# A change to a kernel

A Trainium2 kernel in Tile. Each change is traced through the code before it is run; then its result is given, and at the end why.

## The inputs

From the reference program:

~~~python
D_MODEL = 1024
BATCH = 1
SEQ = 1024
DEPTH = 2
A_HEADS = 4
A_DK = 64
A_DV = 128
B_HEADS = 4
B_DK = 128
B_DV = 128
B_CONV = 5
C_WIDTH = 512
C_CONV = 31
D_HEADS = 8
D_DH = 64
D_GROUPS = ((128, 1), (512, 4), (2048, 16))
REL_BUCKETS = 32
REL_MAX_DIST = 1024
CHUNK = 64
EPS = 1e-6
NEG = -1e30
MIX_EVEN = A_HEADS * A_DV + B_HEADS * B_DV
MIX_ODD = C_WIDTH + D_HEADS * D_DH
B_QKV = B_HEADS * (2 * B_DK + B_DV)
EVEN_SPLITS = (A_HEADS * A_DK, A_HEADS * A_DK, A_HEADS * A_DV, A_HEADS * A_DV, 4 * A_HEADS, B_QKV, 4 * B_HEADS, MIX_EVEN)
ODD_SPLITS = (C_WIDTH, C_WIDTH, D_HEADS * D_DH, D_HEADS * D_DH, D_HEADS * D_DH, MIX_ODD)
EVEN_IN = sum(EVEN_SPLITS)
ODD_IN = sum(ODD_SPLITS)
N_EVEN = (DEPTH + 1) // 2
N_ODD = DEPTH // 2
kernel_name = 'bidir_hybrid_mlstm_gdn_conformer_dilated'
_drawn_inputs = setup_inputs
def setup_inputs(seed: int = 0) -> dict:
    key = jax.random.key(seed)
    ks = jax.random.split(key, 24)
    f32 = jnp.float32
    def nrm(k, shape, sd):
        return jax.random.normal(k, shape, f32) * sd
    forget_b = jnp.linspace(3.0, 6.0, A_HEADS, dtype=f32)
    m_gate_b = jnp.concatenate([nrm(ks[6], (N_EVEN, 2, A_HEADS), 0.1), forget_b + nrm(ks[7], (N_EVEN, 2, A_HEADS), 0.1)], axis=1)
    dt = jnp.exp(jax.random.uniform(ks[8], (N_EVEN, 2, B_HEADS), f32, math.log(1e-3), math.log(1e-1)))
    dt_bias = dt + jnp.log(-jnp.expm1(-dt))
    a_log = jnp.log(jax.random.uniform(ks[9], (N_EVEN, 2, B_HEADS), f32, 1.0, 16.0))
    return {
        'x': nrm(ks[0], (BATCH, SEQ, D_MODEL), 1.0),
        'c': nrm(ks[1], (BATCH, D_MODEL), 1.0),
        'norm_g': 1.0 + nrm(ks[2], (DEPTH, D_MODEL), 0.02),
        'ada_w': nrm(ks[3], (DEPTH, D_MODEL, 3 * D_MODEL), D_MODEL ** -0.5),
        'ada_b': nrm(ks[4], (DEPTH, 3 * D_MODEL), 0.02),
        'ev_w_in': nrm(ks[5], (N_EVEN, D_MODEL, EVEN_IN), D_MODEL ** -0.5),
        'ev_m_gate_b': m_gate_b,
        'ev_dn_dt_bias': dt_bias,
        'ev_dn_a_log': a_log,
        'ev_dn_conv_w': nrm(ks[10], (N_EVEN, B_CONV, B_QKV), B_CONV ** -0.5),
        'ev_m_norm_g': 1.0 + nrm(ks[11], (N_EVEN, A_HEADS * A_DV), 0.02),
        'ev_dn_norm_g': 1.0 + nrm(ks[12], (N_EVEN, B_HEADS * B_DV), 0.02),
        'ev_w_out': nrm(ks[13], (N_EVEN, MIX_EVEN, D_MODEL), MIX_EVEN ** -0.5),
        'od_w_in': nrm(ks[14], (N_ODD, D_MODEL, ODD_IN), D_MODEL ** -0.5),
        'od_dw_w': nrm(ks[15], (N_ODD, C_CONV, C_WIDTH), C_CONV ** -0.5),
        'od_dw_b': nrm(ks[16], (N_ODD, C_WIDTH), 0.02),
        'od_ln_g': 1.0 + nrm(ks[17], (N_ODD, C_WIDTH), 0.02),
        'od_ln_b': nrm(ks[18], (N_ODD, C_WIDTH), 0.02),
        'od_w_out': nrm(ks[19], (N_ODD, MIX_ODD, D_MODEL), MIX_ODD ** -0.5),
        'rel_bias': nrm(ks[20], (REL_BUCKETS, D_HEADS), 0.5),
        'final_g': 1.0 + nrm(ks[21], (D_MODEL,), 0.02),
    }
def setup_inputs(seed=0):
    import zlib
    import numpy as np
    out = dict(_drawn_inputs(seed))
    spreads = {}
    factors = {'norm_g': 3.313,
     'ev_m_norm_g': 8.0,
     'ev_dn_norm_g': 8.0,
     'od_dw_b': 8.0,
     'od_ln_g': 8.0,
     'od_ln_b': 8.0,
     'final_g': 2.746}
    for name, (base, spread) in spreads.items():
        noise = np.random.default_rng([zlib.crc32(name.encode()), seed]).standard_normal(out[name].shape)
        drawn = base * np.exp(spread * noise) if base else spread * noise
        out[name] = jnp.asarray(drawn.astype(out[name].dtype))
    for name, factor in factors.items():
        out[name] = (out[name] * factor).astype(out[name].dtype)
    return out
~~~

## The kernel

This version passes the check below. Parts that the changes do not touch are left out, as marked.

~~~python
from contextlib import ExitStack
import numpy as np
import concourse.bass as bass
import concourse.tile as tile
from concourse import mybir
from concourse.masks import make_identity
from concourse._compat import with_exitstack
F32 = mybir.dt.float32
F32R = mybir.dt.float32r
AF = mybir.ActivationFunctionType
ALU = mybir.AluOpType
AX = mybir.AxisListType
PSUM = bass.MemoryType.PSUM
DRAM = bass.MemoryType.DRAM
P = 128
T = 1024
D = 1024
KT = 8
NCH = 8
# ... lines 20 to 28 left out
def consts():
    sel = np.zeros((P, 2), np.float32)
    for r in range(P):
        if r % 32 < 4:
            sel[r, 0] = 1.0
        elif r % 32 < 8:
            sel[r, 1] = 1.0
# ... lines 36 to 38 left out
    onehot = (t5_bucket(rel)[None, :] == np.arange(32)[:, None]).astype(np.float32)
    times = np.concatenate([(np.abs(r1) <= 64).astype(np.int64), (np.abs(r2) <= 64).astype(np.int64) + (r2 % 4 == 0)])
    seen = np.where(times == 0, 1e30, -np.log(np.maximum(times, 1).astype(np.float64))).astype(np.float32)[None, :]
    return {"sel": sel, "onehot": onehot, "seen": seen}
# ... lines 43 to 50 stand in the diff
    cst = pool("cst", 1)
    pg = pool("pg", 1)
    wk = pool("wk", 2)
    dr = pool("dr", 1, DRAM)
    psi = pool("psi", 2, PSUM)
    psw_s = ExitStack()
    psw = psw_s.enter_context(tc.tile_pool(name="psw", bufs=6, space=PSUM))
    def right(name, bufs):
        st = ExitStack()
        return st, st.enter_context(tc.tile_pool(name=name, bufs=bufs, side="right"))
    PAGES = {"h": 16, "a": 8, "k": 4, "b": 3}
    def page(name, shape=(P, T), dt=F32, tag="b"):
        return pg.tile(list(shape), dt, tag=tag, name=name, bufs=PAGES[tag])
    BANKS = {"t": 1, "A": 2, "B": 2, "C": 1}
    banks = {}
    def bank(name, shape=(P, 512), tag="t"):
        if not banks:
            return psw.tile(list(shape), F32, tag="w", name=name)
        return banks["pool"].tile(list(shape), F32, tag=tag, name=name, bufs=BANKS[tag])
    def ibank(name, shape=(P, 512)):
        return psi.tile(list(shape), F32, tag="in", name=name)
    def f(ap):
        return ap.bitcast(F32)
    def low():
        return tc.high_priority(-100000)
    def behind(ins, first):
        tc.add_manual_dep(ins, first.name, mybir.DependencyInfo(mybir.DependencyClass.NoSync, mybir.DependencyReason.DATA),
# ... lines 78 to 81 left out
    def nm(s):
        uid[0] += 1
        return f"{s}_{uid[0]}"
    def htile(name):
        return wk.tile([P, 512], F32, tag="h", name=nm(name), bufs=3)
    def half(hf):
        return slice(hf * 512, hf * 512 + 512)
    def mm(o, l, r, s, e):
        return nc.tensor.matmul(o, lhsT=l, rhs=r, start=s, stop=e).ins
# ... lines 91 to 97 left out
    def powh(dst, src, n, pos=False):
        nc.gpsimd.tensor_tensor(out=dst, in0=src, in1=expo[:, 1 if pos else 0, 0:n], op=ALU.pow)
    def tr(o, i):
        k = i.shape[0]
        nc.tensor.transpose(o, i, ident[:k, :k])
# ... lines 103 to 115 left out
    def load_ada(c0, tag):
        r = []
        for k2 in range(2):
            shape = [P, 4, 256]
            t_ = page(nm("ada"), shape, tag=tag) if tag else pst.tile(shape, F32, tag="ada", name=nm("ada"), bufs=6)
            nc.sync.dma_start(out=t_, in_=ada_w[0, k2 * 512:k2 * 512 + 512, c0:c0 + 256].rearrange("(k p) c -> p k c", p=P))
            r.append(t_)
        return r
    vec = cst.tile([P, P], F32, name="vec")
    b_ = bank("vecps")
# ... lines 126 to 128 left out
    C_C, C_NG, C_MG, C_DG, C_DWB, C_LG, C_LB, C_AB = 0, 8, 24, 28, 32, 36, 40, 44
# ... lines 130 to 135 left out
    def ada_sum(tiles, name):
        acc = htile(name)[:, 0:256]
        for k in range(KT):
            w_ = tiles[k // 4][:, k % 4, :]
# ... lines 140 to 145 left out
        ps = bank(nm("adaps"))
# ... lines 147 to 176 left out
    def wsplit(w_ap, name):
        raw = wk.tile([P, KT, P], F32, tag="wraw", name=nm("wraw"))
        hi = wk.tile([P, KT, P], F32R, tag="whi", name=nm("whi"))
        lo = wk.tile([P, KT, P], F32R, tag="wlo", name=nm("wlo"))
# ... lines 181 to 186 left out
        nc.scalar.copy(out=hi, in_=raw)
        nc.gpsimd.tensor_tensor(out=lo, in0=raw, in1=f(hi), op=ALU.subtract)
        return hi, lo
    def prod(ps, w, hT_h, ks):
        (hi, lo), (hhi, hlo) = w, hT_h
        for k in ks:
            mm(ps, hi[:, k, :], hhi[k], k == 0, False)
            mm(ps, hi[:, k, :], hlo[k], False, False)
            pace["mm"] = mm(ps, lo[:, k, :], hhi[k], False, k == KT - 1)
    def project(w, hT, name, use):
        for hf in range(2):
            ps = ibank(nm(name))
            prod(ps, w, hT[hf], range(KT))
            use(hf, ps)
    w0 = ev_w_in[0]
    def in0(c0, name, use):
# ... lines 203 to 211 stand in the diff
    wghi = page("wghi", (P, KT, P), F32R)
    wglo = page("wglo", (P, KT, P), F32R)
    zg = page("zg", (P, KT, P))
    nc.gpsimd.memset(zg, 0.0)
    junk0 = page("junk0", tag="k")
    def scale_x(ti):
        r = token_rms(xts[ti], junk0)
        if ti < 4 or ti % 2:
            nc.scalar.mul(out=xts[ti], in_=xts[ti], mul=r)
        else:
            nc.vector.tensor_scalar(out=xts[ti], in0=xts[ti], scalar1=r, scalar2=None, op0=ALU.mult)
    for ti in range(4):
# ... lines 224 to 226 left out
            ada_cols(0, ada_sum(tiles, "ada"), b0)
# ... lines 228 to 231 left out
    nc.scalar.copy(out=wghi, in_=zg)
# ... lines 233 to 250 left out
    for ti in range(4, 8):
# ... lines 252 to 254 left out
    hT = [alloc_hT(0) for _ in range(2)]
# ... lines 256 to 261 left out
        for w_, ps in zip(group, gps[hf]):
# ... lines 263 to 266 left out
    for ti in range(4, 8):
# ... lines 268 to 277 left out
    b_ = bank("cwps")
# ... lines 279 to 292 left out
    ssq = cst.tile([P, NCH, 4], F32, name="ssq")
    ivr = cst.tile([P, NCH, 4], F32, name="ivr")
    def conv_in():
        xp = page(nm("xp"), (P, T + 4))
# ... lines 297 to 300 left out
        w_ = lambda j: cw[:, j * 12 + cidx:j * 12 + cidx + 1]
# ... lines 302 to 307 left out
        for hf in range(2):
            y_ = y[:, half(hf)]
            for j in range(5):
                t_ = y_ if j == 0 else htile("cv")
# ... lines 312 to 321 left out
    def turn(src, q, tag="t"):
        b_ = bank(nm("turn"), tag=tag)
# ... lines 324 to 338 left out
    right_a, pa = right("pa", 1)
    g_row = dr.tile([2, D], F32, name="g_row")
    def modulation():
        for l, c0 in ((0, 2048), (0, 2560), (1, 0), (1, 1024), (1, 512), (1, 1536), (1, 2048), (1, 2560)):
            acc = pa.tile([P, 512], F32, tag="macc", name=nm("macc"), bufs=1)
            for k in range(KT):
                t_ = pa.tile([P, 512], F32, tag="ada", name=nm("ada"), bufs=2)
# ... lines 346 to 370 left out
    for hf in range(2):
        nc.scalar.activation(out=Pg[:, half(hf)], in_=gps[hf][0], func=AF.Identity, scale=gv[:, 1:2], bias=gv[:, 5:6])
    xps = []
    for h in range(2):
        xp, use = conv_in()
        for hf in range(2):
# ... lines 377 to 383 left out
        xp, use = conv_in()
# ... lines 385 to 395 left out
        for r_, pos in zip(rst, (0, P - 1)):
# ... lines 397 to 437 left out
    def bc8(t_, r0=0):
# ... lines 439 to 448 left out
    nc.scalar.mul(out=nmu[0:8], in_=cs2[0:8], mul=-1.0)
# ... lines 450 to 468 left out
    for src, dst in ((cs1, col1), (cs2, col2)):
# ... lines 470 to 498 left out
    def dn_scales():
        nc.vector.tensor_scalar(out=ssk, in0=ssk, scalar1=4.0 * EPS, scalar2=None, op0=ALU.add)
        fl = lambda t_: t_.rearrange("p a b -> p (a b)")
# ... lines 502 to 508 left out
        nc.vector.tensor_tensor(out=ckef, in0=cc, in1=kef, op=ALU.mult)
    def decays(B_, d, ch):
        sel_mask(B_, d)
# ... lines 512 to 519 stand in the diff
        tcs = slice(ch * P, ch * P + P)
        KK = bank(nm("KK"), (P, 4, P), "B")
        for h in range(4):
            mm(KK[:, h, :], kT[h][:, tcs], kT[h][:, tcs], True, True)
        B_ = pn.tile([P, 8, P], F32, tag="N", name=nm("N"), bufs=4)
        nc.sync.dma_start(out=B_, in_=gc_d[:, tcs].rearrange("(o r) l -> o r l", o=1).to_broadcast([P, 8, P]))
        for d in range(2):
            decays(B_[:, 4 * d:4 * d + 4, :], d, ch)
            for h in range(4):
                u = 4 * d + h
# ... lines 530 to 566 stand in the diff
        in0(1552 + h * P, "dq", use)
        y = page(nm("qT"))
        conv5(xp, h, y)
        nc.sync.dma_start(out=qT_d[h], in_=y)
        for q in range(2):
            squares(turn(y, q, tags[q]), ssq, q, h)
    def dn_v(h):
        xp, use = conv_in()
        in0(2576 + h * P, "dv", use)
        y = page(nm("vT"))
        (conv5s if h in () else conv5)(xp, 8 + h, y)
        for q in range(2):
            b_ = turn(y, q)
            t_ = htile("vt")
# ... lines 581 to 587 left out
    def gate_chunk(cidx):
# ... lines 589 to 595 left out
        if cidx < 4:
            u_ = page(nm("mo"))
# ... lines 598 to 603 left out
    right_m, pm = right("pm", 1)
    right_n, pn = right("pn", 1)
    dn_scales()
    for ch in range(NCH):
        dn_system(ch)
    right_n.close()
    right_b, pb = right("pb", 1)
    NL = pb.tile([P, 64, 64], F32, name="NL")
    mq = [page(f"mq{j}", tag="a") for j in range(2)]
    mk = [page(f"mk{j}", tag="a") for j in range(2)]
    oml_d = dr.tile([NCH, P, 4, P], F32, name="oml_d")
# ... lines 615 to 617 left out
    def mlstm_weights(ch):
        tcs = slice(ch * P, ch * P + P)
        Ss = [bank(nm("S"), (P, 2, P), "A") for e in range(2)]
        for q in range(2):
            for e in range(2):
                hp = slice(e * 64, e * 64 + 64)
                mm(Ss[e][:, q, :], mk[q][hp, tcs], mq[q][hp, tcs], True, True)
        for d in range(2):
            E = etile("Em")
# ... lines 627 to 634 left out
    def mlstm_step(j):
        for d in range(2):
            ch = j if d == 0 else NCH - 1 - j
            tcs = slice(ch * P, ch * P + P)
            E = etile("E")
# ... lines 640 to 649 left out
            for q in range(2):
                for e in range(2):
                    h = 2 * q + e
                    hp = slice(e * 64, e * 64 + 64)
# ... lines 654 to 665 left out
            for h in range(4):
                o_ = om[:, h, :]
                src = pss[h % 2][:, h // 2, 0:P]
# ... lines 669 to 712 left out
        for ch in visits[0:4]:
# ... lines 714 to 718 left out
    for step, n in ((dn_q, 0), (m_q, 0), (dn_q, 1), (m_q, 1), (dn_q, 2), (m_k, 0), (dn_q, 3), (m_k, 1), (m_v, 0), (m_v, 1), (m_v, 2), (m_v, 3), (mlstm, 0), (dn_v, 0), (dn_v, 1), (dn_inverse, 0), (dn_v, 2), (dn_v, 3)):
        step(n)
    G1 = (None,None,4,6)
    for cidx, j in enumerate(G1):
# ... lines 723 to 728 stand in the diff
    right_c, pc = right("pc", 2)
    qT = []
    for h in range(4):
        qT.append(page(f"qT{h}", tag="a"))
        nc.sync.dma_start(out=qT[h], in_=qT_d[h])
    ogd = [page(f"ogd{q}", (P, 2, 4, P), tag="a") for q in range(4)]
    at_d = dr.tile([2, NCH, P, 4, P], F32, name="at_d")
    Sst = [None, None]
    seen2 = set()
    def dn_step(j):
        for d in range(2):
            ch = j if d == 0 else NCH - 1 - j
            tcs = slice(ch * P, ch * P + P)
            u8 = slice(4 * d, 4 * d + 4)
            fb, sb = slice(64 * d, 64 * d + 64), slice(64 - 64 * d, 128 - 64 * d)
            Y = pc.tile([P, 4, P], F32, tag="Y", name=nm("Y"))
# ... lines 745 to 753 stand in the diff
                mm(ps[sb, h, :], aux[fb, 1, h, :], aux[fb, 0, h, :], True, True)
            nc.scalar.copy(out=aux[sb, 0], in_=ps[sb])
            ps = bank(nm("T2"), (P, 4, 64), "C")
            for h in range(4):
                mm(ps[fb, h, :], aux[sb, 0, h, :], Y[sb, h, sb], True, True)
            nc.scalar.copy(out=Y[fb, :, sb], in_=ps[fb])
            if ch in seen2:
                B_ = etile(("E", "Em")[d])
                nc.sync.dma_start(out=B_, in_=at_d[d, ch])
            else:
                ps = bank(nm("KQ"), (P, 4, P), "t")
                for h in range(4):
                    mm(ps[:, h, :], kT[h][:, tcs], qT[h][:, tcs], True, True)
                Bs = {}
                for d_ in (d, 1 - d):
                    B_ = Bs[d_] = etile(("E", "Em")[d_])
# ... lines 770 to 772 left out
                B_ = Bs[d]
# ... lines 774 to 789 left out
            if j < NCH - 1:
                ke = pc.tile([P, 4, P], F32, tag="ke", name=nm("ke"), bufs=3)
                nc.sync.dma_start(out=ke, in_=kt_d[tcs])
                v2 = pc.tile([P, 4, P], F32, tag="v2", name=nm("v2"))
# ... lines 794 to 824 left out
    def load_wout(w, gate, tags="h" * 16):
        his, los = [], []
        for k in range(KT):
# ... lines 828 to 830 left out
            hi = page(nm("wohi"), dt=F32R, tag=tags[2 * k])
# ... lines 832 to 838 left out
        hi = wk.tile([P, KT, P], F32R, tag="whi", name=nm("mhi"))
        lo = wk.tile([P, KT, P], F32R, tag="wlo", name=nm("mlo"))
        nc.scalar.copy(out=hi[:, 0:n], in_=m)
# ... lines 842 to 845 left out
        for hf in range(2):
# ... lines 847 to 858 left out
    def mix0(ti, early=False):
# ... lines 860 to 863 left out
        src = [om, ogd[ti // 2][:, ti % 2]]
        for h in range(8):
            nc.scalar.activation(out=junk, in_=src[h // 4][:, h % 4, :], func=AF.Square, scale=128.0 ** -0.5,
                                 accum_out=ss[:, 0, h:h + 1])
# ... lines 868 to 883 left out
    x1_d = dr.tile([T, D], F32, name="x1_d")
# ... lines 885 to 887 left out
    def out0(ti, pool_, after):
# ... lines 889 to 893 left out
        def use(hf, ps):
            s_ = half(hf)
# ... lines 896 to 908 left out
    def half1(hf):
        r = []
        for ti in range(4 * hf, 4 * hf + 4):
# ... lines 912 to 916 left out
            r.append(kept[ti])
# ... lines 918 to 920 left out
    for cidx, j in zip(range(len(G1), 8), (None,None,None,3)):
        with ExitStack() if j is None else tc.issue_after(marks[j]):
            last_gate = gate_chunk(cidx)
    with tc.issue_after(last_gate):
        g0 = pc.tile([P, D], F32, name="g0", bufs=1)
        nc.sync.dma_start(out=g0, in_=g_row[0:1].to_broadcast([P, D]))
        mixed.append(mix0(3, True))
        wo = load_wout(ev_w_out[0], g0)
# ... lines 929 to 934 stand in the diff
    for ti, after in ((1, (0, 5)), (0, (6,))):
        out0(ti, pd, after)
    hT1[0] = alloc_hT(1, ("a", "k"))
    half1(0)
    for ti, after in ((5, (7,)), (6, ()), (7, ())):
# ... lines 940 to 942 left out
    hT = hT1
    oh = page("oh", (P, N1 + N23))
    nc.sync.dma_start(out=oh[0:32], in_=onehot)
    sn = page("sn", (P, N1 + N23))
    nc.sync.dma_start(out=sn[0:8], in_=seen.to_broadcast([8, N1 + N23]))
    rb = pd.tile([32, 8], F32, name="rb", bufs=1)
    nc.sync.dma_start(out=rb, in_=rel_bias)
    for a0, n in ((0, N1), (N1, N23)):
        b_ = bank(nm("rbps"))
        mm(b_[0:8, 0:n], rb, oh[0:32, a0:a0 + n], True, True)
        nc.vector.scalar_tensor_tensor(out=sn[0:8, a0:a0 + n], in0=b_[0:8, 0:n], scalar=-1.0, in1=sn[0:8, a0:a0 + n],
                                       op0=ALU.mult, op1=ALU.add)
    nb_d = dr.tile([8, N1 + N23], F32, name="nb_d")
    nc.sync.dma_start(out=nb_d, in_=sn[0:8])
    z_d = dr.tile([2, 8, P * 513], F32, name="z_d")
    for g, (a0, n) in enumerate(((0, N1), (N1, N23))):
# ... lines 959 to 964 stand in the diff
        project(wsplit(w1[:, c0:c0 + P], name), hT, name, use)
    right_e, pe = right("pe", 2)
    cw1 = pe.tile([P, 124], F32, tag="cw1", name="cw1", bufs=1)
    st = pe.tile([P, P], F32, tag="bias", name="cw1st", bufs=1)
    nc.sync.dma_start(out=st[0:124], in_=od_dw_w[0].rearrange("j (r p) -> (j r) p", p=P))
    b_ = bank("cw1ps")
    tr(b_[:, 0:124], st[0:124])
    nc.vector.tensor_scalar(out=cw1, in0=b_[:, 0:124], scalar1=0.5, scalar2=None, op0=ALU.mult)
    lnv = wk.tile([P, 4, 4], F32, tag="lnv", name="lnv", bufs=1)
    for i, (col, sc) in enumerate(((C_LG, 0.5), (C_LB, 0.5), (C_LG, 0.25), (C_LB, 0.25))):
        nc.vector.tensor_scalar(out=lnv[:, i, :], in0=vec[:, col:col + 4], scalar1=sc, scalar2=None, op0=ALU.mult)
    ones = pe.tile([P, P], F32, name="ones", bufs=1)
    nc.vector.memset(ones, 1.0 / 512.0)
    epsc = cst.tile([P, 1], F32, name="epsc")
# ... lines 979 to 987 stand in the diff
            prod(ps, wb, hT[hf], range(KT))
# ... lines 989 to 1005 stand in the diff
            s_ = half(hf)
            sm = htile("sm")
            nc.gpsimd.tensor_tensor(out=sm, in0=us[0][:, s_], in1=us[1][:, s_], op=ALU.add)
            for i in range(2, 4):
                nc.gpsimd.tensor_tensor(out=sm, in0=sm, in1=us[i][:, s_], op=ALU.add)
            sms.append(sm)
# ... lines 1012 to 1018 stand in the diff
        for hf in range(2):
            s_ = half(hf)
            sq = [htile("sq") for i in range(2)]
            for i in range(4):
                nc.scalar.activation(out=sq[min(i, 1)], in_=us[i][:, s_], func=AF.Square)
# ... lines 1024 to 1030 stand in the diff
            nc.scalar.activation(out=rs, in_=rs, func=AF.Exp, scale=-0.5)
            for i in range(4):
                u_ = us[i][:, s_]
                nc.vector.tensor_tensor(out=u_, in0=u_, in1=rs, op=ALU.mult)
                th = htile("th")
                nc.scalar.activation(out=th, in_=u_, func=AF.Tanh, scale=lnv[:, 0, i:i + 1], bias=lnv[:, 1, i:i + 1])
                nc.scalar.activation(out=u_, in_=u_, func=AF.Identity, scale=lnv[:, 2, i:i + 1], bias=lnv[:, 3, i:i + 1])
# ... lines 1038 to 1053 stand in the diff
        nc.scalar.copy(out=v1[0:64, 0:9:8, :], in_=b_[0:64, 0:2, :])
        for j0, n in ((1, 4), (5, 3)):
            b_ = ibank(nm("vps"), (P, 4, P))
            for j in range(n):
                o_ = 64 + (j0 + j - 1) * P
                tr(b_[:, j, :], vT_[:, o_:o_ + P])
            nc.scalar.copy(out=v1[:, j0:j0 + n, :], in_=b_[:, 0:n, :])
        for q in range(2):
            b_ = ibank(nm("vps"), (P, 4, P))
            for j in range(4):
# ... lines 1064 to 1100 stand in the diff
                    ks[0] = 64
                    tr(tb[0:64, 0, :], pt[:, 64:128])
                    tr(tb[:, 1, :], pt[:, 128:256])
                elif i == 7:
                    ks[1] = 64
                    tr(tb[:, 0, :], pt[:, 0:128])
                    tr(tb[0:64, 1, :], pt[:, 128:192])
                else:
                    tr(tb[:, 0, :], pt[:, 0:128])
                    tr(tb[:, 1, :], pt[:, 128:256])
                tr(tb[:, 2, :], pt[:, 256:384])
                tr(tb[:, 3, :], pt[:, 384:512])
# ... lines 1113 to 1116 left out
                    nc.vector.tensor_copy(out=PT[:, 2:4, :], in_=tb[:, 2:4, :])
                else:
                    nc.vector.tensor_copy(out=PT, in_=tb)
                for k, g, k_, v_ in ((0, 0, ks[0], v1[0:ks[0], i, hp]), (1, 0, ks[1], v1[0:ks[1], i + 1, hp]),
# ... lines 1121 to 1143 stand in the diff
            nc.vector.scalar_tensor_tensor(out=w[:, g], in0=w[:, g], scalar=0.5, in1=mlo, op0=ALU.mult, op1=ALU.mult)
# ... lines 1145 to 1158 stand in the diff
    zt_d = dr.tile([8, P, T], F32, name="zt_d")
    def zgate(j):
        g_ = page(nm("zt"))
        def use(hf, ps):
            gh = g_[:, half(hf)]
            nc.scalar.activation(out=gh, in_=ps, func=AF.Tanh, scale=0.5)
            nc.vector.scalar_tensor_tensor(out=gh, in0=gh, scalar=1.0, in1=ps, op0=ALU.add, op1=ALU.mult)
        in1(2560 + j * P, "z1", use)
        nc.sync.dma_start(out=zt_d[j], in_=g_)
    def gated(j, src):
        g_ = page(nm("zr"))
# ... lines 1170 to 1204 stand in the diff
    accs = {}
    def rows1(ti):
        return slice(ti * P, ti * P + P)
    def load_acc(ti):
        accs[ti] = page(nm("acc"), tag="a")
        nc.sync.dma_start(out=accs[ti], in_=x1_d[rows1(ti), :])
# ... lines 1211 to 1214 left out
    def add_out(ti, ms, k0):
        his, los = wo
        for hf in range(2):
            ps = ibank(nm("y"))
            s_ = half(hf)
# ... lines 1220 to 1228 left out
    for ti in range(EARLY):
# ... lines 1230 to 1233 left out
    for hf in range(2):
        s_ = half(hf)
        nc.vector.tensor_tensor(out=m7[:, s_], in0=m7[:, s_], in1=oT[:, s_], op=ALU.mult)
        nc.scalar.copy(out=m7hi[:, s_], in_=m7[:, s_])
        nc.vector.tensor_tensor(out=m7lo[:, s_], in0=m7[:, s_], in1=f(m7hi[:, s_]), op=ALU.subtract)
    for ti in range(EARLY):
# ... lines 1240 to 1243 left out
    def finish(ti):
        a_ = accs[ti]
# ... lines 1246 to 1248 left out
    for ti in range(EARLY):
# ... lines 1250 to 1260 left out
def kernel(**inputs):
# ... lines 1262 to 1267 left out
    for name in _INS + _CONSTS:
        a = given[name]
        arrays[f"in_{name}_dram"] = a
        args.append(nc.dram_tensor(f"in_{name}_dram", a.shape, mybir.dt.from_np(a.dtype), kind="ExternalInput").ap())
    for i, (shape, dtype) in enumerate(_OUTS):
        dt = mybir.dt.from_np(np.dtype(dtype))
        args.append(nc.dram_tensor(f"out_{i}_dram", shape, dt, kind="ExternalOutput").ap())
# ... lines 1275 to 1278 left out
~~~

## The check

Each version is built for the chip and then run in the instruction-level simulator with its race detector on. The run must end, and the outputs must be finite and agree with the reference within bounds. A version can fail by a data race, a semaphore race, a deadlock, NaN or inf, wrong values, a read of memory that it has not written, or a refusal by the build. The simulator fills memory that was never written with NaN and refuses most reads of bytes that still belong to an earlier tile. Tile gives a tile its slot at its first write; tiles of one tag take their slots in the order in which the code first writes them, while other ready work may be reordered; a deadlock over slots is found when the kernel is built. The race detector takes semaphore waits and drains, with what follows from them, as order. Queue order serves between TensorE's matmuls and transposes, except in the row-tile case below; on another engine it does not order a compute instruction's write after an earlier compute instruction's read, whatever the distance. It also counts as data races, when nothing orders them, two engines on one PSUM bank and 32-partition quadrant, reads included; two matmuls from different row tiles of one tiling mode into one bank and quadrant; and two Pool instructions in which different Q7 cores both read or both write the same 16 partitions, the cores being counted from each operand's start partition. A wait on an engine's compute instruction covers its earlier compute instructions. Most reads of SBUF or PSUM bytes last written under another tensor's name are refused, padding included.

## Change 1, to the kernel above

~~~diff
--- before.py
+++ after.py
@@ -43,8 +43,9 @@
 @with_exitstack
 def trunk(ctx, tc, x, c, norm_g, ada_w, ada_b, ev_w_in, ev_m_gate_b, ev_dn_dt_bias, ev_dn_a_log,
           ev_dn_conv_w, ev_m_norm_g, ev_dn_norm_g, ev_w_out, od_w_in, od_dw_w, od_dw_b, od_ln_g,
-          od_ln_b, od_w_out, rel_bias, final_g, sel, onehot, seen, out):
+          od_ln_b, od_w_out, rel_bias, final_g, sel, onehot, seen, out, dbg=None, upto=99):
     nc = tc.nc
+    dbg = dbg or {}
     def pool(name, bufs, space=None):
         kw = {"space": space} if space is not None else {}
         return ctx.enter_context(tc.tile_pool(name=name, bufs=bufs, **kw))
@@ -203,9 +204,9 @@
         project(wsplit(w0[:, c0:c0 + P], name), hT, name, use)
     ada = [[]]
     for i in range(2):
-        ada[0].append(load_ada(1024 * i, "h"))
         load_x(2 * i)
         load_x(2 * i + 1)
+        ada[0].append(load_ada(1024 * i, "h"))
     wgr = pst.tile([P, KT, 32], F32, name="wgr")
     nc.sync.dma_start(out=wgr[:, :, 0:16], in_=w0[:, 1536:1552].rearrange("(k p) c -> p k c", p=P))
     nc.sync.dma_start(out=wgr[:, :, 16:32], in_=w0[:, 3088:3104].rearrange("(k p) c -> p k c", p=P))
@@ -512,8 +513,8 @@
         for h in range(4):
             nc.scalar.activation(out=B_[:, h, :], in_=B_[:, h, :], func=AF.Exp, bias=ngc[:, ch, 4 * d + h:4 * d + h + 1])
     nd_d = dr.tile([2, NCH, 4, P, P], F32, name="nd_d")
-    xi_d = dr.tile([2, 2, NCH, 4, 64, 64], F32, name="xi_d")
-    xt_d = dr.tile([2, 2, NCH, 4, 64, 64], F32, name="xt_d")
+    nt_d = dr.tile([NCH, 4, P, P], F32, name="nt_d")
+    xl_d = [dr.tile([2, 2, NCH, 4, 64, 64], F32, name=f"xl{i}_d") for i in range(2)]
     def etile(tag):
         return wk.tile([P, 4, P], F32, tag=tag, name=nm("E"), bufs=2)
     def dn_system(ch):
@@ -530,37 +531,36 @@
                 nc.vector.scalar_tensor_tensor(out=B_[:, u, :], in0=KK[:, h, :], scalar=ncc[:, ch, u:u + 1],
                                                in1=B_[:, u, :], op0=ALU.mult, op1=ALU.mult)
             nc.sync.dma_start(out=nd_d[d, ch].rearrange("h j i -> j h i"), in_=B_[:, 4 * d:4 * d + 4, :])
+        ps = bank(nm("NT"), (P, 4, P), "A")
+        for h in range(4):
+            tr(ps[:, h, :], B_[:, 4 + h, :])
+        Nt = pn.tile([P, 4, P], F32, tag="NT", name=nm("Nt"), bufs=2)
+        nc.scalar.copy(out=Nt, in_=ps)
+        nc.sync.dma_start(out=nt_d[ch].rearrange("h i j -> i h j"), in_=Nt)
     def dn_inverse(n):
-        iv = lambda shape: pb.tile(shape, F32, tag="iv", name=nm("iv"), bufs=1)
-        lane = lambda t_, d: t_[d].rearrange("b c h j i -> (b c h) (j i)")
-        blk = lambda d, b, j0, n: nd_d[d, :, :, 64 * b + j0:64 * b + j0 + n, 64 * b:64 * b + 64].rearrange("c h j i -> (c h) j i")
-        for b in range(2):
-            nc.sync.dma_start(out=NL[32 * b:32 * b + 32], in_=blk(0, b, 0, 64))
+        iv = lambda shape: pb.tile(shape, F32, tag="iv", name=nm("iv"), bufs=2)
+        for d, src in enumerate((nd_d[0], nt_d)):
+            for b in range(2):
+                bs = slice(64 * b, 64 * b + 64)
+                nc.sync.dma_start(out=NL[64 * d + 32 * b:64 * d + 32 * b + 32],
+                                  in_=src[:, :, bs, bs].rearrange("c h j i -> (c h) j i"))
         flat = NL.rearrange("p a b -> p (a b)")
-        for q in range(4):
-            r_ = iv([P, 16, 64])
-            for b in range(2):
-                nc.sync.dma_start(out=r_[64 + 32 * b:96 + 32 * b], in_=blk(1, b, 16 * q, 16))
-            nc.scalar.copy(out=flat[64:128, (3 - q) * 1024:(4 - q) * 1024], in_=r_.rearrange("p a b -> p (a b)")[64:128, ::-1])
         for k in range(62, 0, -1):
             m = 63 - k
-            t_ = iv([P, k, m])
-            nc.vector.tensor_tensor(out=t_, in0=NL[:, 0:k, k:k + 1].to_broadcast([P, k, m]),
-                                    in1=NL[:, k:k + 1, k + 1:64].to_broadcast([P, k, m]), op=ALU.mult)
-            nc.vector.tensor_tensor(out=NL[:, 0:k, k + 1:64], in0=NL[:, 0:k, k + 1:64], in1=t_, op=ALU.add)
+            halves = [(0, k)] if k * m <= 512 else [(0, k // 2), (k // 2, k)]
+            ts = [iv([P, b_ - a_, m]) for a_, b_ in halves]
+            for t_, (a_, b_) in zip(ts, halves):
+                nc.vector.tensor_tensor(out=t_, in0=NL[:, a_:b_, k:k + 1].to_broadcast([P, b_ - a_, m]),
+                                        in1=NL[:, k:k + 1, k + 1:64].to_broadcast([P, b_ - a_, m]), op=ALU.mult)
+            for t_, (a_, b_) in zip(ts, halves):
+                nc.vector.tensor_tensor(out=NL[:, a_:b_, k + 1:64], in0=NL[:, a_:b_, k + 1:64], in1=t_, op=ALU.add)
         nc.vector.memset(flat[:, 0:4096:65], 1.0)
-        nc.sync.dma_start(out=lane(xi_d, 0), in_=flat[0:64])
-        for q in range(4):
-            r_ = iv([P, T])
-            nc.scalar.copy(out=r_[64:128], in_=flat[64:128, (3 - q) * 1024:(4 - q) * 1024][:, ::-1])
-            nc.sync.dma_start(out=lane(xi_d, 1)[:, q * 1024:(q + 1) * 1024], in_=r_[64:128])
-        for q in range(4):
-            r_ = iv([P, 16, 64])
-            nc.scalar.copy(out=r_[0:64], in_=NL[0:64, :, q * 16:q * 16 + 16].rearrange("p a b -> p b a"))
-            nc.scalar.copy(out=r_[64:128], in_=NL[64:128, ::-1, 48 - q * 16:64 - q * 16][:, :, ::-1].rearrange("p a b -> p b a"))
-            for d in range(2):
-                nc.sync.dma_start(out=lane(xt_d, d)[:, q * 1024:(q + 1) * 1024],
-                                  in_=r_[64 * d:64 * d + 64].rearrange("p a b -> p (a b)"))
+        lane = lambda t_: t_.rearrange("d b c h j i -> (d b c h) (j i)")
+        nc.sync.dma_start(out=lane(xl_d[0]), in_=flat)
+        for q in range(8):
+            r_ = iv([P, 8, 64])
+            nc.scalar.copy(out=r_, in_=NL[:, :, q * 8:q * 8 + 8].rearrange("p a b -> p b a"))
+            nc.sync.dma_start(out=lane(xl_d[1])[:, q * 512:(q + 1) * 512], in_=r_.rearrange("p a b -> p (a b)"))
     qT_d = dr.tile([4, P, T], F32, name="qT_d")
     def dn_q(h, tags="tB"):
         xp, use = conv_in()
@@ -723,6 +723,13 @@
         with ExitStack() if j is None else tc.issue_after(mmarks[j]):
             gate_chunk(cidx)
     assert next(pace["gen"], None) is None and pace.get("done")
+    if upto == 3:
+        for q in range(8):
+            nc.sync.dma_start(out=dbg["oml"][:, q * 4:(q + 1) * 4, :], in_=oml_d[q])
+        right_b.close()
+        right_m.close()
+        right_a.close()
+        return
     right_b.close()
     right_m.close()
     right_a.close()
@@ -745,9 +752,9 @@
             nc.gpsimd.memset(Y[sb, :, fb], 0.0)
             for b in range(2):
                 bs = slice(b * 64, b * 64 + 64)
-                nc.sync.dma_start(out=Y[bs, :, bs], in_=xi_d[d, b, ch].rearrange("h j i -> j h i"))
+                nc.sync.dma_start(out=Y[bs, :, bs], in_=xl_d[d][d, b, ch].rearrange("h j i -> j h i"))
             aux = pc.tile([P, 2, 4, 64], F32, tag="aux", name=nm("aux"))
-            nc.sync.dma_start(out=aux[fb, 0], in_=xt_d[d, d, ch].rearrange("h j i -> j h i"))
+            nc.sync.dma_start(out=aux[fb, 0], in_=xl_d[1 - d][d, d, ch].rearrange("h j i -> j h i"))
             nc.sync.dma_start(out=aux[fb, 1], in_=nd_d[d, ch, :, fb, sb].rearrange("h j i -> j h i"))
             ps = bank(nm("T1"), (P, 4, 64), "C")
             for h in range(4):
@@ -929,6 +936,12 @@
         for ti, after in ((3, (4,)), (4, (2,)), (2, (1,))):
             out0(ti, None, after)
     fold(1, 0, 8)
+    if upto == 4:
+        for q in range(4):
+            nc.sync.dma_start(out=dbg["ogd"][:, q * 8:(q + 1) * 8, :], in_=ogd[q].rearrange("p a b c -> p (a b) c"))
+        nc.sync.dma_start(out=dbg["ssq"], in_=ssq.rearrange("p a b -> p (a b)"))
+        right_c.close()
+        return
     right_c.close()
     right_d, pd = right("pd", 2)
     hT1 = [None, None]
@@ -959,6 +972,18 @@
         for h in range(8):
             nc.sync.dma_start(out=z_d[g, h].rearrange("(q l) -> q l", l=513)[:, 0:n],
                               in_=nb_d[h:h + 1, a0:a0 + n].to_broadcast([P, n]))
+    if upto == 5:
+        for ti in range(8):
+            t_ = page(nm("dbg"))
+            nc.sync.dma_start(out=t_, in_=x1_d[ti * P:(ti + 1) * P, :])
+            nc.sync.dma_start(out=dbg["x1"][ti * P:(ti + 1) * P, :], in_=t_)
+        for k in range(8):
+            t_ = page(nm("dbg"))
+            for hf in range(2):
+                nc.vector.tensor_tensor(out=t_[:, hf * 512:hf * 512 + 512], in0=f(hT[hf][0][k]), in1=f(hT[hf][1][k]), op=ALU.add)
+            nc.sync.dma_start(out=dbg["h1"][k * P:(k + 1) * P, :], in_=t_)
+        right_d.close()
+        return
     right_d.close()
     w1 = od_w_in[0]
     def in1(c0, name, use):
@@ -979,9 +1004,7 @@
     nc.vector.memset(epsc, EPS)
     def glu(cidx):
         u_ = page(nm("gbt"))
-        xp = page(nm("xp31"), (P, T + 30), tag="h")
-        nc.gpsimd.memset(xp[:, 0:15], 0.0)
-        nc.gpsimd.memset(xp[:, T + 15:T + 30], 0.0)
+        xp = page(nm("xp31"), tag="h")
         wb, wa = [wsplit(w1[:, c0 + cidx * P:c0 + cidx * P + P], "g") for c0 in (512, 0)]
         for hf in range(2):
             ps = ibank(nm("gb"))
@@ -989,17 +1012,35 @@
             nc.scalar.activation(out=u_[:, half(hf)], in_=ps, func=AF.Tanh, scale=0.5)
             ps = ibank(nm("ga"))
             prod(ps, wa, hT[hf], range(KT))
-            nc.vector.scalar_tensor_tensor(out=xp[:, 15 + hf * 512:527 + hf * 512], in0=u_[:, half(hf)], scalar=1.0, in1=ps,
+            nc.vector.scalar_tensor_tensor(out=xp[:, half(hf)], in0=u_[:, half(hf)], scalar=1.0, in1=ps,
                                            op0=ALU.add, op1=ALU.mult)
         return xp
+    us = [page(nm("u"), tag="h") for j in range(4)]
+    def taps(cidx):
+        for j in [15] + [j for j in range(31) if j != 15]:
+            yield j - 15, cw1[:, j * 4 + cidx:j * 4 + cidx + 1]
+    def conv31s(cidx, xp):
+        y = us[cidx]
+        for t0 in (0, 512):
+            for d, w_ in taps(cidx):
+                lo, hi = max(t0, -d), min(t0 + 512, T - d)
+                if d == 0:
+                    nc.scalar.activation(out=y[:, lo:hi], in_=xp[:, lo:hi], func=AF.Identity, scale=w_,
+                                         bias=vec[:, C_DWB + cidx:C_DWB + cidx + 1])
+                else:
+                    t_ = htile("cv")[:, 0:hi - lo]
+                    nc.scalar.mul(out=t_, in_=xp[:, lo + d:hi + d], mul=w_)
+                    nc.gpsimd.tensor_tensor(out=y[:, lo:hi], in0=y[:, lo:hi], in1=t_, op=ALU.add)
     def conv31(cidx, xp):
         y = us[cidx]
-        w_ = lambda j: cw1[:, j * 4 + cidx:j * 4 + cidx + 1]
-        nc.vector.tensor_scalar(out=y, in0=xp[:, 0:T], scalar1=w_(0), scalar2=vec[:, C_DWB + cidx:C_DWB + cidx + 1],
-                          op0=ALU.mult, op1=ALU.add)
-        for j in range(1, 31):
-            nc.vector.scalar_tensor_tensor(out=y, in0=xp[:, j:j + T], scalar=w_(j), in1=y, op0=ALU.mult, op1=ALU.add)
-        return y
+        for d, w_ in taps(cidx):
+            lo, hi = max(0, -d), min(T, T - d)
+            if d == 0:
+                nc.vector.tensor_scalar(out=y, in0=xp, scalar1=w_, scalar2=vec[:, C_DWB + cidx:C_DWB + cidx + 1],
+                                        op0=ALU.mult, op1=ALU.add)
+            else:
+                nc.vector.scalar_tensor_tensor(out=y[:, lo:hi], in0=xp[:, lo + d:hi + d], scalar=w_, in1=y[:, lo:hi],
+                                               op0=ALU.mult, op1=ALU.add)
     def layer_norm():
         sms = []
         for hf in range(2):
@@ -1012,7 +1053,7 @@
         yield
         for hf in range(2):
             s_ = half(hf)
-            b_ = ibank(nm("mean"))
+            b_ = bank(nm("mean"), tag="tC"[hf])
             mm(b_, ones, sms[hf], True, True)
             for i in range(4):
                 nc.vector.tensor_tensor(out=us[i][:, s_], in0=us[i][:, s_], in1=b_, op=ALU.subtract)
@@ -1024,7 +1065,7 @@
                 if i:
                     nc.gpsimd.tensor_tensor(out=sq[0], in0=sq[0], in1=sq[1], op=ALU.add)
             yield
-            v_ = ibank(nm("var"))
+            v_ = bank(nm("var"), tag="tC"[hf])
             mm(v_, ones, sq[0], True, True)
             rs = htile("rstd")
             nc.scalar.activation(out=rs, in_=v_, func=AF.Ln, bias=epsc)
@@ -1038,16 +1079,33 @@
                 nc.vector.scalar_tensor_tensor(out=u_, in0=th, scalar=1.0, in1=u_, op0=ALU.add, op1=ALU.mult)
         for j in range(4):
             gated(j, us[j])
-    od_d = [dr.tile([T, 132], F32, name=f"od_d{p_}") for p_ in range(4)]
+    od_d = [dr.tile([2, T, 132], F32, name=f"od_d{p_}") for p_ in range(4)]
     r4 = lambda t_: t_.rearrange("p (n r) -> p r n", r=4)
     def qkv(p_):
-        tag = ("a", "h")[p_ % 2]
-        qT_, kT_, vT_ = page(nm("aq"), tag=tag), page(nm("ak"), tag=tag), page(nm("av"))
-        in1(1024 + p_ * P, "aq", lambda hf, ps: nc.scalar.mul(out=qT_[:, half(hf)], in_=ps, mul=-0.125))
-        in1(1536 + p_ * P, "ak", lambda hf, ps: nc.scalar.copy(out=kT_[:, half(hf)], in_=ps))
+        tag = "aaha"[p_]
+        Q = [page(nm("aq"), dt=F32R, tag=tag) for e in range(2)]
+        K = [page(nm("ak"), dt=F32R, tag=tag) for e in range(2)]
+        KL, vT_ = page(nm("akl"), dt=F32R, tag="h"), page(nm("av"))
+        own = [slice(64 * e, 64 * e + 64) for e in range(2)]
+        def use_q(hf, ps):
+            s_ = half(hf)
+            for e in range(2):
+                hp, op = own[e], own[1 - e]
+                nc.scalar.mul(out=Q[e][hp, s_], in_=ps[hp], mul=-0.125)
+                nc.vector.scalar_tensor_tensor(out=Q[e][op, s_], in0=ps[hp], scalar=-0.125, in1=f(Q[e][hp, s_]),
+                                               op0=ALU.mult, op1=ALU.subtract)
+        def use_k(hf, ps):
+            s_ = half(hf)
+            for e in range(2):
+                hp, op = own[e], own[1 - e]
+                nc.scalar.copy(out=K[e][hp, s_], in_=ps[hp])
+                nc.vector.tensor_tensor(out=KL[hp, s_], in0=ps[hp], in1=f(K[e][hp, s_]), op=ALU.subtract)
+                nc.gpsimd.tensor_copy(out=K[e][op, s_], in_=f(K[e][hp, s_]))
+        in1(1024 + p_ * P, "aq", use_q)
+        in1(1536 + p_ * P, "ak", use_k)
         in1(2048 + p_ * P, "av", lambda hf, ps: nc.scalar.copy(out=vT_[:, half(hf)], in_=ps))
         v1 = pe.tile([P, 9, P], F32, tag="v1", name=nm("v1"))
-        v2 = page(nm("v2"), (P, 8, P), tag=tag)
+        v2 = page(nm("v2"), (P, 8, P), tag="h")
         b_ = ibank(nm("vps"), (P, 4, P))
         tr(b_[0:64, 0, :], vT_[:, 0:64])
         tr(b_[0:64, 1, :], vT_[:, 960:1024])
@@ -1064,37 +1122,39 @@
                 i = q * 4 + j
                 tr(b_[:, j, :], r4(vT_)[:, i // 2, (i % 2) * P:(i % 2) * P + P])
             nc.scalar.copy(out=v2[:, q * 4:q * 4 + 4, :], in_=b_)
-        return qT_, kT_, v1, v2
+        return Q, K, KL, v1, v2
     def attention(p_, t_in):
-        qT_, kT_, v1, v2 = t_in
+        Q, K, KL, v1, v2 = t_in
         bias = pe.tile([P, 2, 640], F32, tag="bias", name=nm("bias"), bufs=1)
         for e in range(2):
             for g, (b0, n) in enumerate(((0, 256), (256, 384))):
                 nc.sync.dma_start(out=bias[:, e, b0:b0 + n],
                                   in_=z_d[g, 2 * p_ + e, 0:P * 512].rearrange("(q l) -> q l", l=512)[:, 127:127 + n])
-        o1 = page(nm("o1"), (P, 8, P), tag=("a", "h")[p_ % 2])
-        st1 = wk.tile([P, 8, 4], F32, tag="st1", name=nm("st1"))
         for i in range(8):
             c0, c1 = (64, 256) if i == 0 else (0, 192) if i == 7 else (0, 256)
             hb = i % 2
             ob = bank(nm("ob"), (P, 2, 2, 64), "tC"[hb])
-            o2 = wk.tile([P, 132], F32, tag="o2", name=nm("o2"))
+            o2 = wk.tile([P, 2, 132], F32, tag="o2", name=nm("o2"))
             for e in range(2):
                 hp = slice(64 * e, 64 * e + 64)
                 ps = bank(nm("sc"), tag="A")
-                mm(ps[:, c0:c1], qT_[hp, i * P:i * P + P], kT_[hp, i * P - 64 + c0:i * P - 64 + c1], True, True)
-                mm(ps[:, 256:512], r4(qT_)[hp, i // 2, hb * P:hb * P + P], r4(kT_)[hp, i // 2, :], True, True)
+                q1, k1 = slice(i * P, i * P + P), slice(i * P - 64 + c0, i * P - 64 + c1)
+                q2 = slice(hb * P, hb * P + P)
+                mm(ps[:, c0:c1], Q[e][:, q1], K[e][:, k1], True, False)
+                mm(ps[:, c0:c1], Q[e][hp, q1], KL[hp, k1], False, True)
+                mm(ps[:, 256:512], r4(Q[e])[:, i // 2, q2], r4(K[e])[:, i // 2, :], True, False)
+                mm(ps[:, 256:512], r4(Q[e])[hp, i // 2, q2], r4(KL)[hp, i // 2, :], False, True)
                 pt = wk.tile([P, 512], F32, tag=("E", "Em")[e], name=nm("pt"), bufs=2)
                 PT = pe.tile([P, 4, P], F32, tag="PT", name=nm("PT"), bufs=4)
-                mn1, mn2 = st1[:, i, 2 + e:3 + e], o2[:, 130 + e:131 + e]
+                mn1, mn2 = o2[:, 0, 130 + e:131 + e], o2[:, 1, 130 + e:131 + e]
                 x1_, x2_ = pt[:, c0:c1], pt[:, 256:512]
                 g0_ = 256 + (1 - hb) * P
                 nc.vector.tensor_tensor_reduce(out=x1_, in0=ps[:, c0:c1], in1=bias[:, e, c0:c1], scale=1.0, scalar=1e30,
                                                op0=ALU.add, op1=ALU.min, accum_out=mn1)
                 nc.vector.tensor_tensor_reduce(out=x2_, in0=ps[:, 256:512], in1=bias[:, e, g0_:g0_ + 256], scale=1.0,
                                                scalar=1e30, op0=ALU.add, op1=ALU.min, accum_out=mn2)
-                nc.scalar.activation(out=x1_, in_=x1_, func=AF.Exp, scale=-1.0, bias=mn1, accum_out=st1[:, i, e:e + 1])
-                nc.scalar.activation(out=x2_, in_=x2_, func=AF.Exp, scale=-1.0, bias=mn2, accum_out=o2[:, 128 + e:129 + e])
+                nc.scalar.activation(out=x1_, in_=x1_, func=AF.Exp, scale=-1.0, bias=mn1, accum_out=o2[:, 0, 128 + e:129 + e])
+                nc.scalar.activation(out=x2_, in_=x2_, func=AF.Exp, scale=-1.0, bias=mn2, accum_out=o2[:, 1, 128 + e:129 + e])
                 tb = bank(nm("pT"), (P, 4, P), "B")
                 ks = [P, P]
                 if i == 0:
@@ -1121,23 +1181,23 @@
                                      (2, 1, P, v2[:, i - hb, hp]), (3, 1, P, v2[:, i - hb + 1, hp])):
                     for c in (0, 64):
                         mm(ob[c:c + 64, g, e, :], PT[0:k_, k, c:c + 64], v_, k % 2 == 0, k % 2 == 1)
-            nc.scalar.copy(out=o1[:, i, :], in_=ob[:, 0].rearrange("p e d -> p (e d)"))
-            nc.scalar.copy(out=o2[:, 0:P], in_=ob[:, 1].rearrange("p e d -> p (e d)"))
-            nc.sync.dma_start(out=od_d[p_].rearrange("(h q r) d -> h r q d", h=2, r=4)[hb, i // 2], in_=o2)
+            nc.scalar.copy(out=o2[:, :, 0:P], in_=ob.rearrange("p g e d -> p g (e d)"))
+            nc.sync.dma_start(out=od_d[p_][0, i * P:i * P + P], in_=o2[:, 0])
+            nc.sync.dma_start(out=od_d[p_][1].rearrange("(h q r) d -> h r q d", h=2, r=4)[hb, i // 2], in_=o2[:, 1])
             yield
-        n2 = pe.tile([P, 8, 132], F32, tag="n2", name=nm("n2"), bufs=1)
-        nc.sync.dma_start(out=n2, in_=od_d[p_].rearrange("(i q) d -> q i d", q=P))
-        yield o1, st1, n2
-    def combine(o1, st1, n2, tags, bank_):
+        n12 = pe.tile([P, 2, 8, 132], F32, tag="n2", name=nm("n12"), bufs=1)
+        nc.sync.dma_start(out=n12, in_=od_d[p_].rearrange("g (i q) d -> q g i d", q=P))
+        yield n12
+    def combine(n12, tags, bank_):
         w = wk.tile([P, 2, 8, 2], F32, tag="cw_", name=nm("w"), bufs=1)
         dn = wk.tile([P, 2, 8, 2], F32, tag="cd_", name=nm("dn"), bufs=1)
         mlo = wk.tile([P, 8, 2], F32, tag="cm_", name=nm("mlo"), bufs=1)
-        nc.vector.tensor_tensor(out=mlo, in0=st1[:, :, 2:4], in1=n2[:, :, 130:132], op=ALU.min)
-        nc.vector.tensor_tensor(out=w[:, 0], in0=mlo, in1=st1[:, :, 2:4], op=ALU.subtract)
-        nc.vector.tensor_tensor(out=w[:, 1], in0=mlo, in1=n2[:, :, 130:132], op=ALU.subtract)
+        o1, n2 = n12[:, 0], n12[:, 1]
+        nc.vector.tensor_tensor(out=mlo, in0=o1[:, :, 130:132], in1=n2[:, :, 130:132], op=ALU.min)
+        for g in range(2):
+            nc.vector.tensor_tensor(out=w[:, g], in0=mlo, in1=n12[:, g, :, 130:132], op=ALU.subtract)
         nc.scalar.activation(out=w, in_=w, func=AF.Exp)
-        nc.vector.tensor_tensor(out=dn[:, 0], in0=w[:, 0], in1=st1[:, :, 0:2], op=ALU.mult)
-        nc.vector.tensor_tensor(out=dn[:, 1], in0=w[:, 1], in1=n2[:, :, 128:130], op=ALU.mult)
+        nc.vector.tensor_tensor(out=dn, in0=w, in1=n12[:, :, :, 128:130], op=ALU.mult)
         nc.vector.tensor_tensor(out=mlo, in0=dn[:, 0], in1=dn[:, 1], op=ALU.add)
         nc.vector.reciprocal(out=mlo, in_=mlo)
         for g in range(2):
@@ -1145,14 +1205,14 @@
         wb = lambda g: w[:, g].rearrange("p i (e o) -> p i e o", o=1).to_broadcast([P, 8, 2, 64])
         v4 = lambda t_: t_.rearrange("p i (e d) -> p i e d", e=2)
         nc.gpsimd.tensor_tensor(out=v4(n2[:, :, 0:P]), in0=v4(n2[:, :, 0:P]), in1=wb(1), op=ALU.mult)
-        nc.gpsimd.tensor_tensor(out=v4(o1), in0=v4(o1), in1=wb(0), op=ALU.mult)
-        nc.gpsimd.tensor_tensor(out=o1, in0=o1, in1=n2[:, :, 0:P], op=ALU.add)
+        nc.gpsimd.tensor_tensor(out=v4(o1[:, :, 0:P]), in0=v4(o1[:, :, 0:P]), in1=wb(0), op=ALU.mult)
+        nc.gpsimd.tensor_tensor(out=o1[:, :, 0:P], in0=o1[:, :, 0:P], in1=n2[:, :, 0:P], op=ALU.add)
         yield
         oT = page(nm("oT"), tag=tags)
         for q in range(2):
             b_ = bank_(nm("oTps"), (P, 4, P))
             for j in range(4):
-                tr(b_[:, j, :], o1[:, q * 4 + j, :])
+                tr(b_[:, j, :], o1[:, q * 4 + j, 0:P])
             nc.scalar.copy(out=oT[:, half(q)], in_=b_.rearrange("p a b -> p (a b)"))
         yield oT
     mix1_d = dr.tile([8, P, T], F32, name="mix1_d")
@@ -1170,35 +1230,41 @@
         nc.sync.dma_start(out=g_, in_=zt_d[j])
         nc.gpsimd.tensor_tensor(out=g_, in0=g_, in1=src, op=ALU.mult)
         nc.sync.dma_start(out=mix1_d[j], in_=g_)
-    xps = [glu(cidx) for cidx in range(4)]
-    us = [page(nm("u"), tag="h") for cidx in range(4)]
+    xps = [None] * 4
+    xps[0] = glu(0)
+    xps[1] = glu(1)
+    conv31s(0, xps[0])
+    conv31(1, xps[1])
+    xps[2] = glu(2)
+    xps[3] = glu(3)
+    conv31(2, xps[2])
     ins = qkv(0)
-    for cidx in range(2):
-        conv31(cidx, xps[cidx])
+    conv31(3, xps[3])
     parts = None
-    fill = [(4, 0, 1), (5, 2, 3), (6, 7), ()]
+    fill = [(0,1,2,3,4),(5,),(6,7),()]
     for p_ in range(4):
         steps = attention(p_, ins)
-        comb = combine(*parts, "b", ibank) if p_ else None
-        norm = layer_norm() if p_ == 2 else iter(())
+        comb = combine(parts, "b", ibank) if p_ else None
         for i, parts in enumerate(steps):
-            if i in (1, 3, 5, 6):
-                next(norm, None)
             if comb and i == 2:
                 next(comb)
             if comb and i == 4:
                 gated(3 + p_, next(comb))
         if p_ == 0:
-            for j in (2, 3):
-                conv31(j, xps[j])
-        for j in fill[p_]:
-            zgate(j)
-        if p_ < 3:
+            for j in fill[p_]:
+                zgate(j)
+            ins = qkv(1)
+            for _ in layer_norm():
+                pass
+        else:
+            for j in fill[p_]:
+                zgate(j)
+        if 0 < p_ < 3:
             ins = qkv(p_ + 1)
-    g1 = pe.tile([P, D], F32, name="g1", bufs=1)
+    g1 = page("g1", tag="h")
     nc.sync.dma_start(out=g1, in_=g_row[1:2].to_broadcast([P, D]))
     wo = load_wout(od_w_out[0], g1, "kkkk" + "h" * 12)
-    comb = combine(*parts, "a", lambda name, shape: bank(name, shape, "B"))
+    comb = combine(parts, "a", lambda name, shape: bank(name, shape, "B"))
     next(comb)
     m7 = page("m7", tag="a")
     nc.sync.dma_start(out=m7, in_=zt_d[7])
~~~

### Trace

1. Inventory, in diff order.
- `trunk` gains `dbg=None, upto=99`, with three `if upto == …` exits.
- `load_x` moves before `load_ada`.
- `xi_d`/`xt_d` become `nt_d` and `xl_d[0..1]`.
- `dn_system` adds an "A" bank, four transposes, `Nt` (pn tag "NT", 2 bufs) and a DMA.
- `dn_inverse` loads d=1 transposed, has `iv` at 2 bufs and splits the updates in halves.
- `dn_step` reads `xl_d`.
- `glu` loses its padding. `conv31s` is new (ACT and Pool), and `conv31` clips its taps.
- The mean/var banks move from psi to tags "t"/"C".
- `qkv` makes F32R `Q`, `K`, `KL`, and the scores become two matmuls each.
- `o2` becomes [P,2,132], `od_d` [2,T,132], `n12` [P,2,8,132]; `o1`/`st1` go.
- The driver order changes, and `g1` becomes an "h" page.

2. Debug exits. `upto` defaults to 99, so none of 3, 4, 5 matches and `dbg[...]` is never indexed. The `load_x` swap only permutes loads of separate tiles; the `load_x` body is left out.

3. Is the transposed system correct? `B_[:, 4 + h, :]` is d=1's N as [j,i]. `tr` puts [i,j] in `ps`, and `nt_d[ch]` stores h,i,j. All four `tr` outputs are written before the copy, 4×128 fp32 = one bank. A diagonal block of the transpose is the transpose of that block, so `src[:, :, bs, bs]` gives an upper triangular block in partitions 64 to 127, matching the d=0 form. The old reversed copies did the same job by another route.

4. The elimination loop.
- k=62, m=1: 62 elements, one half.
- k=31, m=32: 992 > 512, so halves (0,15) and (15,31); the larger is 16×32 = 512.
- k=33, m=30: 17×30 = 510. k=1, m=62: one half.
Both products read row k and column k. The adds write rows below k in columns k+1 upward, so neither product's input is altered. Two `iv` tiles live together fit 2 bufs. The diagonal memset runs from 0 to 4095 by 65: 64 entries.

5. Which copy is read? `lane(xl_d[0])` maps partition 64d+32b+4c+h. `xl_d[0][0]` is X for d=0, and `xl_d[0][1]` is X transposed for d=1. `xl_d[1]` holds the other orientation of each. `Y` reads `xl_d[d][d,b,ch]`: X for both d. `aux` reads `xl_d[1-d][d,d,ch]`: the transpose for both. The q loop writes 8×512 = 4096 columns, so everything read is written.

6. Space on the right. pn: N 4×4096 B plus NT 2×2048 B = 20480 B. pb: NL 16384 B plus `iv` 2×2048 B = 20480 B, its old total as well. pb opens where pn closed, above the same pa and pm, so pn needs no more than a height already fitted. Later, `n2` grows by 4224 B while `g1` releases 4096 B of pe. `o2` adds 1056 B over two buffers and `st1` frees 256 B. "h" pages drop from 4216 B to 4096 B, sixteen times, which outweighs both.

7. Convolution bounds. `taps` starts with j=15, d=0, which writes all of y (or the half) first.
- d=-15, t0=0: y[15:512] from xp[0:497].
- d=-15, t0=512: y[512:1024] from xp[497:1009].
- d=15, t0=512: y[512:1009] from xp[527:1024].
The omitted positions are the former zeros. `us` is bound before either conv is called.

8. `qkv` values. `Q[e][hp]` holds rounded -0.125q and `Q[e][op]` its residual. `K[e]` holds rounded k on both halves, and `KL[hp]` the residual. The 128-row product gives (qhi+qlo)·khi; the 64-row one adds qhi·klo. Only qlo·klo is lost, which is tiny. Every partition of each tile has a writer before PE reads it.

9. Operand legality. `scalar_tensor_tensor` reads one PSUM and one SBUF input with the same start partition and writes 64 partitions at the other half. `KL` does the same without a shift. The Pool copy reads SBUF only, through `f(...)`, and writes F32R, as `lo` in `wsplit` does. The ibank is read by ACT and DVE in turn; Tile tracks and serialises same-bank use.

10. Does the Pool copy's partition shift race? `nc.gpsimd.tensor_copy(out=K[e][op…], in_=f(K[e][hp…]))` uses cores 0 to 3 in both directions. e=0 reads 0–63 and writes 64–127; e=1 is the reverse. Those two share no read partitions and no write partitions. A neighbouring full-width `wsplit` subtract, however, writes partitions 64–79 by core 4, where the copy's core 0 writes. Their bytes differ, and no printed data dependency joins them. By the Trainium skill's GPSIMD reference, consecutive Pool instructions are no barrier between cores. The printed kernel already has `nc.gpsimd.memset(Y[sb, :, fb], 0.0)` starting at partition 64, but its Pool neighbours are left out. This stays open as the main risk: no printed line shows a missing wait, since Tile makes the waits.

11. Score matmuls: 128 rows, then 64 rows at 64e, into one bank. Within one `ps` only one 64-row tile appears, since e is fixed; heads use separate "A" tiles. The two widths are different tiling modes with overlapping rows, so the counted two-row-tile case does not arise. Flags: start/stop on columns c0:c1 closes before start on 256:512 clears the bits, so no open group is lost. i=0 reads K[0:192], i=7 K[832:1024].

12. Slots. Before, four `xps` and four `us` shared 16 "h" pages with `hT1`, which likely holds 8 of them. Now xps0, xps1, us0, us1, xps2, xps3, us2, KL fill 8 more. `v2` and us3 can take the slots that xps0 and xps1 free once `conv31s` and `conv31(1)` end. qkv(1): KL and v2 follow attention(0). qkv(2): six "h", with `us` released by `layer_norm`: 8+6+2 = 16. Tag "a": four per qkv for p_ = 0, 1 and 3, with qkv's previous four released by a finished attention. `g1` plus twelve weight pages is 13. No cycle appears; `alloc_hT` is left out.

13. Stored rows. `o2` is filled at 0:128, 128+e and 130+e for both g, so all 132 columns exist before both DMAs. `n12` "(i q)" restores rows. `combine` takes minima from 130:132 and sums from 128:130, for both g. `zt_d` 0–4 precedes gated 0–4, then 5 before p_=2, and 6 and 7 before p_=3 and the tail.

14. Mean and var banks. Tags "t" and "C" are free after attention(0); each is consumed by DVE or ACT before reuse. `sms` and `sq` need three `htile` slots with releases in order.

15. Weighing. Values, orientation, bounds and slot counts all close. The riskiest new access is the partition-shifting Pool copy of `K`: its own pair is disjoint, while its relation to full-width Pool neighbours rests on Tile's waits. The forecast is a pass, with a data race as the likeliest alternative.

Verdict before the run: it passes the check (chance of passing: 73 in 100).

### Result

The version passed the check.

## Why change 1 passed

A near version produced NaN or inf:

~~~text
NonfiniteError: zt_d_7270 has 131072 nan elements, 100%
~~~

From that version to this one:

~~~diff
--- before.py
+++ after.py
@@ -205,7 +205,7 @@
     ada = [[]]
     for i in range(2):
-        ada[0].append(load_ada(1024 * i, "h"))
         load_x(2 * i)
         load_x(2 * i + 1)
+        ada[0].append(load_ada(1024 * i, "h"))
     wgr = pst.tile([P, KT, 32], F32, name="wgr")
     nc.sync.dma_start(out=wgr[:, :, 0:16], in_=w0[:, 1536:1552].rearrange("(k p) c -> p k c", p=P))
@@ -1054,5 +1054,5 @@
         for hf in range(2):
             s_ = half(hf)
-            b_ = ibank(nm("mean"))
+            b_ = bank(nm("mean"), tag="tC"[hf])
             mm(b_, ones, sms[hf], True, True)
             for i in range(4):
@@ -1066,5 +1066,5 @@
                     nc.gpsimd.tensor_tensor(out=sq[0], in0=sq[0], in1=sq[1], op=ALU.add)
             yield
-            v_ = ibank(nm("var"))
+            v_ = bank(nm("var"), tag="tC"[hf])
             mm(v_, ones, sq[0], True, True)
             rs = htile("rstd")
@@ -1233,14 +1233,14 @@
     xps = [None] * 4
     xps[0] = glu(0)
+    xps[1] = glu(1)
     conv31s(0, xps[0])
-    xps[1] = glu(1)
     conv31(1, xps[1])
     xps[2] = glu(2)
+    xps[3] = glu(3)
     conv31(2, xps[2])
-    xps[3] = glu(3)
     ins = qkv(0)
     conv31(3, xps[3])
     parts = None
-    fill = [(0,1,2,3),(4,5),(6,7),()]
+    fill = [(0,1,2,3,4),(5,),(6,7),()]
     for p_ in range(4):
         steps = attention(p_, ins)
@@ -1254,4 +1254,5 @@
             for j in fill[p_]:
                 zgate(j)
+            ins = qkv(1)
             for _ in layer_norm():
                 pass
@@ -1259,5 +1260,5 @@
             for j in fill[p_]:
                 zgate(j)
-        if p_ < 3:
+        if 0 < p_ < 3:
             ins = qkv(p_ + 1)
     g1 = page("g1", tag="h")
~~~

The easiest break was the order between `zgate(j)`, which writes `zt_d[j]`, and `gated(j, src)`, which reads it back. While `attention(1)` is consumed, `i == 4` calls `gated(3 + p_, next(comb))`, that is `gated(4, …)`. That call comes before the `p_ = 1` branch runs its own fill. Gate 4 must therefore be stored by `fill[0]`. The line `fill = [(0,1,2,3,4),(5,),(6,7),()]` does this. Gates 0 to 3 also precede `layer_norm()`, gate 5 precedes `p_ = 2`, gate 6 precedes `p_ = 3`, and gate 7 precedes the tail's read.

The near version had `(0,1,2,3),(4,5)`. Its read of `zt_d[4]` was issued before any write to it. Tile orders a read after earlier writes in the code; it cannot supply a write that comes later. The message gives 131072 NaN elements, 100%. This is 128 × 1024, one slice of `zt_d`. It names no slice; likely it is slice 4, the only one that is read too early. The rule comes from the code's order together with the checker's NaN fill of unwritten memory.

The kernel before the change was protected by `fill = [(4, 0, 1), …]`.

The trace in hindsight. The forecast was right. Step 13 decided it: "zt_d 0–4 precedes gated 0–4, then 5 before p_=2". That is the exact order which the near version broke.

The recount agrees on the 512 and 510 element halves, 20480 B for both right pools, 16 "h" pages and the tap bounds.

Step 12 rests partly on `alloc_hT`, which is left out; the pass settles that the build found no slot deadlock. Step 10 left open the shifted Pool copy of `K` beside full-width Pool work. The pass settles this for the checker's run only, not for the chip. The left-out body of `load_x` in step 2 caused no failure either.

To carry over. When a change reorders a driver that stores slices to DRAM and reads them back, list for each index the trip that writes it and the trip that reads it, counting reads made inside a generator loop before the fill that follows it.
